# A change to a kernel

A Trainium2 kernel in raw Bass. Each change is traced through the code before it is run; then its result is given, and at the end why.

## The inputs

From the reference program:

~~~python
D_MODEL = 2048
BATCH = 1
SEQ = 256
DEPTH = 2
HEAD_DIM = 128
DN_HEADS = 6
DN_CONV = 4
DN_CHUNK = 64
POOL_WINDOWS = (2, 4, 8, 16)
POOL_GROUPS = 4
POOL_GROUP_DIM = 128
SWA_HEADS = 6
SWA_KV_HEADS = 2
SWA_WINDOW = 128
SWA_BLOCK = 128
ROPE_THETA = 10000.0
D_FF = 5632
FFN_CONV = 3
NORM_EPS = 1e-6
DN_W = DN_HEADS * HEAD_DIM
POOL_W = POOL_GROUPS * POOL_GROUP_DIM
SWA_W = SWA_HEADS * HEAD_DIM
SWA_KV_W = SWA_KV_HEADS * HEAD_DIM
MIX_W = DN_W + POOL_W + SWA_W
IN_SIZES = (3 * DN_W, DN_W, DN_HEADS, DN_HEADS, POOL_W, SWA_W, SWA_KV_W, SWA_KV_W)
IN_W = int(sum(IN_SIZES))
IN_OFFSETS = tuple(int(v) for v in np.cumsum(IN_SIZES)[:-1])
kernel_name = "hybrid_parallel_heads_deltanet_pool_swa"
_drawn_inputs = setup_inputs
def setup_inputs(seed: int = 0) -> dict:
    key = jax.random.key(seed)
    ks = jax.random.split(key, 24)
    f32 = jnp.float32
    def nrm(k, shape, scale):
        return jax.random.normal(k, shape, f32) * scale
    def gain(k, shape):
        return 1.0 + 0.02 * jax.random.normal(k, shape, f32)
    x = jax.random.normal(ks[0], (BATCH, SEQ, D_MODEL), f32)
    offs = jax.random.randint(ks[1], (BATCH, 1), 0, 1024)
    positions = (offs + jnp.arange(SEQ)[None, :]).astype(jnp.int32)
    dt = jnp.exp(jax.random.uniform(ks[2], (DEPTH, DN_HEADS), f32, math.log(1e-3), math.log(1e-1)))
    return {
        "x": x,
        "positions": positions,
        "norm_mix_pre": gain(ks[3], (DEPTH, D_MODEL)),
        "w_in": nrm(ks[4], (DEPTH, D_MODEL, IN_W), D_MODEL ** -0.5),
        "dn_conv_w": nrm(ks[5], (DEPTH, DN_CONV, 3 * DN_W), DN_CONV ** -0.5),
        "dn_a_log": jnp.log(jax.random.uniform(ks[6], (DEPTH, DN_HEADS), f32, 1.0, 16.0)),
        "dn_dt_bias": dt + jnp.log(-jnp.expm1(-dt)),
        "dn_norm_w": gain(ks[7], (DEPTH, HEAD_DIM)),
        "pool_w": nrm(ks[8], (DEPTH, POOL_GROUPS, POOL_GROUP_DIM, POOL_GROUP_DIM), POOL_GROUP_DIM ** -0.5),
        "pool_scale": gain(ks[9], (DEPTH, POOL_W)),
        "swa_sinks": nrm(ks[10], (DEPTH, SWA_HEADS), 1.0),
        "w_out": nrm(ks[11], (DEPTH, MIX_W, D_MODEL), MIX_W ** -0.5),
        "norm_mix_post": gain(ks[12], (DEPTH, D_MODEL)),
        "norm_ffn_pre": gain(ks[13], (DEPTH, D_MODEL)),
        "ffn_w_up": nrm(ks[14], (DEPTH, D_MODEL, 2 * D_FF), D_MODEL ** -0.5),
        "ffn_conv_w": nrm(ks[15], (DEPTH, FFN_CONV, 2 * D_FF), FFN_CONV ** -0.5),
        "ffn_conv_b": nrm(ks[16], (DEPTH, 2 * D_FF), 0.01),
        "ffn_w_down": nrm(ks[17], (DEPTH, D_FF, D_MODEL), D_FF ** -0.5),
        "norm_ffn_post": gain(ks[18], (DEPTH, D_MODEL)),
    }
def setup_inputs(seed=0):
    import zlib
    import numpy as np
    out = dict(_drawn_inputs(seed))
    spreads = {}
    factors = {'dn_norm_w': 3.948, 'pool_scale': 3.342, 'ffn_conv_b': 4.825, 'norm_ffn_post': 3.385}
    for name, (base, spread) in spreads.items():
        noise = np.random.default_rng([zlib.crc32(name.encode()), seed]).standard_normal(out[name].shape)
        drawn = base * np.exp(spread * noise) if base else spread * noise
        out[name] = jnp.asarray(drawn.astype(out[name].dtype))
    for name, factor in factors.items():
        out[name] = (out[name] * factor).astype(out[name].dtype)
    return out
~~~

## The kernel

This version passes the check below. Parts that the changes do not touch are left out, as marked.

~~~python
from contextlib import ExitStack
import concourse.bass as bass
import itertools
import numpy as np
from concourse import mybir
F32 = mybir.dt.float32
F32R = mybir.dt.float32r
I32 = mybir.dt.int32
ALU = mybir.AluOpType
ACT = mybir.ActivationFunctionType
AX = mybir.AxisListType
P = 128
D = 2048
T = 256
# ... lines 15 to 19 left out
DN_TILES = 3 * DN_H
# ... lines 21 to 25 left out
SWA_H, SWA_KV = 6, 2
REP = SWA_H // SWA_KV
# ... lines 28 to 38 left out
COL_SV = COL_SK + SWA_KV * HD
# ... lines 40 to 46 left out
HEAD = [(COL_SK, 40), (COL_SV, 42), (COL_SQ, 0), (COL_SQ + 256, 2), (COL_SQ + 512, 4)]
# ... lines 48 to 50 left out
OUT_ROWS = [10, 12, 14, 0, 2, 6, 8, 4]
# ... lines 52 to 55 left out
            + [(kind, x) for x in range(EARLY) for kind in (("k0", "k1") if x < SOON else ("k0", "k1", "c3"))]
            + [(kind, x) for x in range(EARLY, 8) for kind in ("k0", "k1", "c2", "c3")])
LAST = ((0, 0), (0, 1), (0, 2), (1, 0), (1, 1), (0, 3), (1, 2), (1, 3))
X_REST = {12: 5, 14: 6, 16: 7}
X_FREE = [2, 2, 2, 2, 3]
X_ACT = {6: 0, 7: 1, 8: 2, 9: 3, 10: 4}
X_DVE = {5: 0, 6: 1, 7: 2, 8: 3, 9: 4}
BANKS = (((2, 3, 0, 4), (6, 7, 1, 5)), ((1, 5, 0, 2), (6, 7, 3, 4)))
TURNED = tuple([(a, 0), (b, 0)] + [(bank, n) for bank in rest for n in range(2)]
               for a, b, rest in ((1, 0, (5, 6, 7, 3, 4, 6, 7)), (0, 4, (3, 6, 7, 1, 5, 6, 7))))
ALL_PLACES = {n: n for n in range(16)}
FILL_SWA = dict(scores=8, turned=4, out=4)
FILL_FULL = dict(turned=8, normed=2, products=2, n_turned=1, residual=(1, 1, 1, 1, 1), step=(1, 1, 1, 1, 2), uw=2,
                 states=(0.5, 0.5, 0.5, 0.5), steps=(0.5, 0.5, 0.5), out=2.5, end=0)
FILL_LAST = dict(turned=7, normed=2, products=2, n_turned=1, residual=(1, 1, 1, 1, 1), step=(1, 1, 1, 1, 1), uw=2,
# ... lines 71 to 82 stand in the diff
R_FC = R_ONE
R_FB = R_FC + FFN_TAPS * 2 * FT
R_ALL = R_FB + 2 * FT
FROWS = R_ALL - R_ONE
C_ID, C_U, C_LS, C_BD = 0, P, 2 * P, 3 * P
C_SWA = 4 * P
C_COR = C_SWA + 3 * P
C_INVF = C_COR + NPOOL * 16
C_SGN = C_INVF + 1
C_ALL = C_SGN + 1
def constants():
    c = np.zeros((P, C_ALL), np.float32)
    i, j = np.arange(P)[:, None], np.arange(P)[None, :]
    same = (i // CH) == (j // CH)
# ... lines 97 to 110 left out
def trunk(nc, a, out):
    with ExitStack() as ctx:
# ... lines 113 to 115 left out
        def sem(name):
            if name not in used:
                used[name] = ctx.enter_context(nc.semaphore(name))
            return used[name]
# ... lines 120 to 130 left out
        scr = sb("scratch", [P, 18, 512])
        const = sb("const", [P, C_ALL])
        cos_t = sb("cos_t", [P, T])
# ... lines 134 to 139 left out
        gate_g = sb("gate_g", [P, 7, 4])
# ... lines 141 to 148 left out
        ps = ctx.enter_context(nc.psum_tensor("ps", [P, 8, 512], F32))
# ... lines 150 to 153 left out
        inv_pair = inv_rms[:].unsqueeze(1).broadcast_to([P, 2, T])
        h_tok = scr[:, 0:8, :].rearrange("p a (b n) -> p (a b n)", b=1).rearrange("p (t d) -> p t d", t=TT)
        w_post = scr[:, 8:12, :]
        squares = scr[:, 12:16, :]
        y_ab = scr[:, 16:18, :].rearrange("p a (b n) -> p a b n", b=2)
        half = scr[:, 0:2, :].rearrange("p a (b n) -> p a b n", b=2)
        summed = scr[:, 2:4, :].rearrange("p a (b n) -> p a b n", b=2)
        (q_s, k_s, v_s, z_s, attn, _, _, kbeg, kdec, vb, pw, resid, u_m, e1, e2, vs, gb, eg_row) = (
            scr[:, i, :] for i in range(18))
        inv, o_m, low_m = v_s, e1, e1
        v_new, state = vs[:, 0:256], vs[:, 256:512]
        wq = scr[:, 5:7, :].rearrange("p a (m n) -> p (a m) n", m=2).rearrange("p m (c n) -> p m c n", c=4)
        w_of, qd_of = wq[:, :, 0:4:3, :], wq[:, :, 1:3, :]
        RESID_BANKS, STEP_BANKS = (3, 2), (6, 5)
        def chunk(ap, c):
            return mats(ap)[CH * c:CH * (c + 1), :, CH * c:CH * (c + 1)]
        def places(i, c):
            n = (5 - 2 * c) * CH
            flat_scr = scr[:, :, :].rearrange("p a n -> p (a n)")[:, i * 512 + CH * c:i * 512 + CH * c + 2 * n]
            return flat_scr.rearrange("p (h b n) -> p h b n", h=2, n=CH)[:, :, 0:3:2, :]
        def halves(ap):
# ... lines 175 to 181 stand in the diff
        rows2 = act_t[:, T_DN + 1:T_DN + 4, :].rearrange("p a n -> p (a n)").rearrange("p (l b n) -> p l b n", l=DEPTH, b=3)
        flat = act_t[:, T_QKV:T_Z, :].rearrange("p a n -> p (a n)")
        win = [flat[:, i * NPOOL * (T + 16):(i + 1) * NPOOL * (T + 16)].rearrange("p (g n) -> p g n", g=NPOOL)
               for i in range(2)]
        def mats(ap):
            return ap.rearrange("p (m n) -> p m n", m=4)
        def over(vec4):
            return vec4.unsqueeze(2).broadcast_to([P, 4, P])
        w_in = a["w_in"].rearrange("l (k p) n -> l p k n", p=P)
        w_up = a["ffn_w_up"].rearrange("l (k p) n -> l p k n", p=P)
        w_out = a["w_out"].rearrange("l (k p) n -> l p k n", p=P)
        w_down = a["ffn_w_down"].rearrange("l (k p) n -> l p k n", p=P)
        raw_a = raw[:, :, :].rearrange("p s (k n) -> p s k n", n=256)
        raw_b = raw[:, :, :].rearrange("p s (k n) -> p s k n", n=D)
# ... lines 196 to 251 left out
        def gates_act(act, l):
# ... lines 253 to 255 left out
            act.activation(gtmp[:, 1], gtmp[:, 1], ACT.Exp, scale=-1.0)
            act.activation(gtmp[:, 2], ba[:, :, 0:DN_H].rearrange("p t h -> p h t"), ACT.Exp, scale=-1.0)
# ... lines 258 to 266 left out
        def swa_act(act, l, kv, more, last, begin):
            v = l * SWA_KV + kv + 1
            act.wait_ge(sem("v_turned"), v)
            act.activation(v_tok, ps[:, 2, 0:T], ACT.Copy).then_inc(sem("v_tok_ready"), 1)
# ... lines 271 to 281 left out
            for i in range(REP):
                ins = act.activation(prob_t[:, i, :], ps[:, 5 + i, 0:3 * P], ACT.Copy)
# ... lines 284 to 289 left out
        def pool_act(act, l):
            act.wait_ge(sem("pool_mixed"), l + 1)
            for g in range(NPOOL):
                ins = act.activation(act_t[:, T_POOL + g, :], ps[:, 3 + 3 * (g // 2), (g % 2) * T:(g % 2 + 1) * T],
                                     ACT.Copy, scale=par_all[:, l, R_PS + g:R_PS + g + 1])
            ins.then_inc(sem("pool_out"), 1)
        def silu_qkv(act, l, g, ahead=0, parts=(0, 1, 2)):
            bufs = ((0, T_QKV), (1, T_QKV + DN_H), (2, T_QKV + 2 * DN_H))
            hold(act, sem("dn_tapped"), l * 9 + 3 * g + (3 * ahead + parts[-1] + 1))
            for dst, t0 in (bufs[i] for i in parts):
                two = act_t[:, bass.ds(2 * g + (2 * ahead + t0), 2), :].rearrange("p a (t c n) -> p a t c n", t=2, c=2)
                act.activation(places(dst, 0), two[:, :, :, 0, :], ACT.Silu)
                act.activation(places(dst, 1), two[:, :, :, 1, :], ACT.Silu).then_inc(sem("dn_silued"), 1)
        def delta_act(act, l, g, more, begin, ahead, last=False):
            v = l * NG + g + 1
            act.wait_ge(sem("kv_turned"), 2 * v - 1)
            act.wait_ge(sem("o_turned"), v)
            act.activation(e2, ps[:, 3, :], ACT.Square).then_inc(sem("k_squared"), 1)
            for c in range(2):
                act.activation(halves(e1)[:, :, 1 - c, :], halves(q_s)[:, :, c, :],
                               ACT.Square).then_inc(sem("q_squared"), 1)
            act.wait_ge(sem("delta_out"), v)
            hold(act, sem("evacuated"), l * A_PAIRS + 4 * g + (P_GROUP + 4 + 2))
# ... lines 313 to 320 stand in the diff
            act.activation(eg_row, ps[:, 2, :], ACT.Exp).then_inc(sem("eg_spread"), 1)
            more(3, 4)
            more(5)
            for k in range(5):
                act.wait_ge(sem("residual"), 5 * v - 4 + k)
                for c in range(2):
                    act.activation(chunk(resid, c), chunk(ps[:, RESID_BANKS[c], :], c),
                                   ACT.Copy).then_inc(sem("resid_copied"), 1)
                if k == 0:
                    begin(0)
# ... lines 331 to 336 stand in the diff
                act.preload_act_table_set("silu_and_others")
            act.wait_ge(sem("attn_ready"), v)
            ahead((0, 1))
            begin(2)
            more(12, 13)
            ahead((2,))
            act.wait_ge(sem("o_done"), v)
            for c in range(2):
                r = slice(CH * (1 - c), CH * (2 - c))
                act.activation(e2[r, :], ps[r, state_bank(c), :], ACT.Square).then_inc(sem("o_squared"), 1)
            for c in range(2):
                r = slice(CH * (1 - c), CH * (2 - c))
                act.activation(o_m[r, :], ps[r, state_bank(c), :], ACT.Copy).then_inc(sem("o_copied"), 1)
            more(14, 15)
        def gate_x_dve(dve, l):
            dve.drain()
            dve.tensor_tensor(gtmp[:, 0], ba[:, :, DN_H:NBA].rearrange("p t h -> p h t"),
                              heads_all[:, l, 1, :].unsqueeze(2).broadcast_to([P, DN_H, TT]), ALU.add)
            dve.drain().then_inc(sem("gate_x"), 1)
        def gates_dve(dve, l):
# ... lines 357 to 359 left out
            dve.tensor_scalar(gtmp[:, 2], gtmp[:, 2], 1.0, None, ALU.add)
            dve.drain()
            dve.tensor_tensor(gtmp[:, 0], gtmp[:, 0], gtmp[:, 1], ALU.add)
            dve.reciprocal(gate[:, 2], gtmp[:, 2])
            dve.drain()
            dve.scalar_tensor_tensor(gate[:, 0], gtmp[:, 0], -1.0,
                                     heads_all[:, l, 0, :].unsqueeze(2).broadcast_to([P, DN_H, TT]), ALU.mult, ALU.mult)
            dve.drain().then_inc(sem("gate_g_ready"), 1)
        def decays_dve(dve, l):
            dve.wait_ge(sem("gate_summed"), l + 1)
            dve.tensor_copy(gate[:, 1].rearrange("p h t -> p (h t)"), ps[:, 7, 0:12])
            dve.drain()
            dve.tensor_tensor(gtmp[:, 3].rearrange("p h t -> p (h t)"), ps[:, 7, 12:24],
                              gate[:, 1].rearrange("p h t -> p (h t)"), ALU.subtract)
            dve.drain().then_inc(sem("gate_sums"), 1)
        def rope_dve(dve, l, kv):
            q3 = act_t[:, T_SQ + 3 * kv:T_SQ + 3 * kv + 3, :]
            k1 = act_t[:, T_SK + kv:T_SK + kv + 1, :]
# ... lines 378 to 389 stand in the diff
            dve.scalar_tensor_tensor(prob, ps[:, 3:6, 0:3 * P], QSCALE,
                                     const[:, C_SWA:C_SWA + 3 * P].unsqueeze(1).broadcast_to([P, REP, 3 * P]),
                                     ALU.mult, ALU.add)
            dve.drain()
            dve.tensor_reduce(soft[:, 0, :, 0], prob[:, :, 0:P], AX.X, ALU.max)
            dve.tensor_reduce(soft[:, 0, :, 1], prob[:, :, P:3 * P], AX.X, ALU.max)
            dve.drain()
            sinks = heads_all[:, l, 2, 3 * kv:3 * kv + 3].unsqueeze(2).broadcast_to([P, REP, 2])
            dve.tensor_tensor(soft[:, 0], soft[:, 0], sinks, ALU.max)
            dve.drain()
            dve.tensor_scalar(soft[:, 1], soft[:, 0], -1.0, None, ALU.mult)
            dve.tensor_tensor(soft[:, 2], sinks, soft[:, 0], ALU.subtract)
            dve.drain().then_inc(sem("max_ready"), 1)
            more(0)
            taps(-1)
            dve.wait_ge(sem("exps_done"), v)
            dve.tensor_tensor(soft[:, 3], soft[:, 3], soft[:, 2], ALU.add)
            dve.drain()
            dve.reciprocal(soft[:, 3], soft[:, 3])
            dve.drain()
            for b, sl in ((0, slice(0, P)), (1, slice(P, 3 * P))):
                n = P * (b + 1)
                dve.tensor_tensor(prob[:, :, sl], prob[:, :, sl],
                                  soft[:, 3, :, b].unsqueeze(2).broadcast_to([P, REP, n]), ALU.mult)
# ... lines 414 to 421 stand in the diff
            dve.tensor_copy(act_t[:, T_SQ + 3 * kv:T_SQ + 3 * kv + 2, :].rearrange("p a n -> p (a n)"), ps[:, 3, :])
            dve.tensor_copy(act_t[:, T_SQ + 3 * kv + 2, :], ps[:, 4, 0:T])
            dve.drain().then_inc(sem("swa_out"), 1)
            more(6, 7)
        def delta_dve(dve, l, g, more, sums, taps, windowed=None):
            v = l * NG + g + 1
            last = windowed is not None
            dve.drain()
            dve.tensor_copy(gate_g[:], gate[:, :, bass.ds(2 * g, 2), :].rearrange("p v h t -> p v (h t)"))
            dve.drain()
            G, GC, BETA, EG, KD = (gate_g[:, i, :] for i in range(5))
            dve.tensor_copy(mats(gb), over(G)).then_inc(sem("g_spread"), 1)
            dve.wait_ge(sem("k_squared"), v)
            dve.tensor_reduce(vec[:, 1, :], mats(e2), AX.X, ALU.add)
            dve.tensor_tensor(vec[:, 6, :], BETA, EG, ALU.mult)
            dve.drain()
# ... lines 438 to 444 stand in the diff
            dve.drain()
# ... lines 446 to 451 stand in the diff
            dve.drain().then_inc(sem("scaled"), 1)
            more(1)
            dve.wait_ge(sem("gc_rows"), v)
            dve.tensor_tensor(mats(gb), mats(ps[:, 2, :]), over(GC), ALU.subtract)
            dve.drain()
            dve.tensor_scalar(e1, gb, 0.0, None, ALU.max)
            dve.tensor_scalar(e2, gb, 0.0, None, ALU.min)
            dve.drain().then_inc(sem("decay_arg"), 1)
            dve.tensor_scalar(vec[:, 4, :], ps[:, 5, 0:4], -2.0 * EPS * HD, EPS * EPS * HD, ALU.mult, ALU.add)
            more(2)
            dve.wait_ge(sem("decayed"), v)
            for m in range(4):
                em = mats(e1)[:, m, :]
                dve.scalar_tensor_tensor(em, em, vec[:, 10, m:m + 1], lower, ALU.mult, ALU.mult)
# ... lines 466 to 469 left out
            dve.tensor_tensor(mats(low_m), ident.unsqueeze(1).broadcast_to([P, 4, P]), mats(pw), ALU.subtract)
            dve.wait_ge(sem("n_turned"), v)
            dve.tensor_tensor(mats(inv), mats(ps[:, 5, :]), ident.unsqueeze(1).broadcast_to([P, 4, P]),
                              ALU.add).then_inc(sem("inv_ready"), 2)
# ... lines 474 to 476 left out
            dve.tensor_tensor(mats(e2), mats(e2), upper.unsqueeze(1).broadcast_to([P, 4, P]), ALU.mult)
# ... lines 478 to 481 left out
                if 1 <= k < DN_TAPS:
                    taps(0, (k,))
                dve.wait_ge(sem("inv_product"), 5 * v - 4 + k)
                for c in range(2):
                    dve.scalar_tensor_tensor(chunk(inv, c), chunk(inv, c), 2.0, chunk(ps[:, STEP_BANKS[c], :], c),
                                             ALU.mult, ALU.subtract).then_inc(sem("inv_ready"), 1)
                dve.drain()
                if k == 0:
                    dve.drain()
                    dve.wait_ge(sem("qk_done"), v)
                    dve.tensor_tensor(attn, ps[:, 7, :], e2, ALU.mult).then_inc(sem("attn_ready"), 1)
                if last and k == 1:
                    sums(1, 1)
            more(9)
# ... lines 496 to 503 stand in the diff
            dve.wait_ge(sem("u_copied"), v)
            for n in range(4):
                t, c = n // 2, n % 2
                for h in range(2):
                    m, b = 2 * h + t, c ^ h
                    r = slice(CH * b, CH * (b + 1))
                    dve.wait_ge(sem("ws_done"), 8 * v - 7 + 2 * n + h)
                    dve.tensor_tensor(v_new[r, h * P:(h + 1) * P], mats(u_m)[r, m, :],
                                      mats(ps[r, state_bank(b), :])[:, m, :],
                                      ALU.subtract).then_inc(sem("v_new_ready"), 1)
                if last and n == 0:
                    more(11)
                if not last and n < 3:
                    taps(2, (1 + n,))
                if not last and n == 3:
                    more(11)
                if n < 3:
                    for h in range(2):
                        dve.wait_ge(sem("state_add"), 6 * v - 5 + 2 * n + h)
                        sh = state[:, h * P:(h + 1) * P]
                        dve.scalar_tensor_tensor(sh, sh, gate_g[:, 5 + (c ^ h), 2 * h + t:2 * h + t + 1],
                                                 ps[:, 3 + 4 * h, 0:P], ALU.mult,
                                                 ALU.add).then_inc(sem("state_ready"), 1)
# ... lines 527 to 531 left out
            dve.tensor_reduce(vec[:, 8, :], mats(e2), AX.X, ALU.add)
            dve.drain()
            dve.scalar_tensor_tensor(vec[:, 8, :], vec[:, 8, :], 1.0 / HD, vec[:, 4, :], ALU.mult, ALU.add)
# ... lines 535 to 538 left out
            dve.tensor_tensor(mats(o_m), mats(o_m), over(vec[:, 9, :]), ALU.mult).then_inc(sem("o_ready"), 1)
# ... lines 540 to 547 left out
                                     ALU.mult, ALU.mult)
            dve.drain().then_inc(sem("delta_out"), 1)
        def gates_pe(pe, l):
            pe.wait_ge(sem("gate_g_ready"), l + 1)
            gm = gate[:, 0].rearrange("p h t -> p (h t)")
            chunk0, chunk1 = (block[:, CH * c:CH * c + 1].broadcast_to([P, P]) for c in range(2))
            for i, w in enumerate((upper, block, chunk0, chunk1)):
                ins = pe.matmul(ps[:, 7, 12 * i:12 * (i + 1)], w, gm, start=True, stop=True)
            ins.then_inc(sem("gate_summed"), 1)
        def swa_pe(pe, l, kv, more):
            v = l * SWA_KV + kv + 1
            pe.wait_ge(sem("swa_out"), v)
            pe.wait_ge(sem("evacuated"), l * A_PAIRS + 5)
            for t in range(TT):
                ins = pe.transpose(ps[:, 2, t * P:(t + 1) * P], act_t[:, T_SV + kv, t * P:(t + 1) * P], ident)
# ... lines 563 to 570 stand in the diff
                hold(pe, sem("gate_exp"), l + 1)
            pe.wait_ge(sem("p_ready"), v)
            for i in range(REP):
                for b in range(3):
                    ins = pe.transpose(ps[:, 5 + i, b * P:(b + 1) * P], prob[:, i, b * P:(b + 1) * P], ident)
            ins.then_inc(sem("p_turned"), 1)
            more(FILL_SWA["turned"])
            pe.wait_ge(sem("v_tok_ready"), v)
            pe.wait_ge(sem("prob_t_ready"), v)
            for i in range(REP):
                bank, c = 3 + i // 2, (i % 2) * T
                pt = prob_t[:, i, :]
                pe.matmul(ps[:, bank, c:c + P], v_tok[:, 0:P], pt[:, 0:P], start=i != 1, stop=True,
                          skip_group_check=True)
                pe.matmul(ps[:, bank, c + P:c + T], v_tok[:, 0:P], pt[:, P:2 * P], start=False, stop=False,
# ... lines 586 to 597 left out
        def delta_pe(pe, l, g, more, fill, tail=None, begin=False):
            def four(bank, w, r):
                w, r = mats(w), mats(r)
# ... lines 601 to 609 left out
            def turn(bank, src):
                for m in range(4):
                    ins = pe.transpose(ps[:, bank, m * P:(m + 1) * P], mats(src)[:, m, :], ident)
                return ins
            v = l * NG + g + 1
            def turn_kv(v):
                for i, src in enumerate((k_s, v_s)):
                    pe.wait_ge(sem("dn_silued"), 4 * v - 2 + i)
                    turn(3 + i, src).then_inc(sem("kv_turned"), 1)
# ... lines 619 to 621 left out
            more(fill["turned"])
            pe.wait_ge(sem("q_squared"), 2 * v)
            for m in range(4):
                pe.matmul(ps[:, 5, m:m + 1], mats(e1)[:, m, :], mhalf[:, 0:1], start=True, stop=True)
            pe.wait_ge(sem("g_spread"), v)
            for m in range(4):
                ins = pe.matmul(ps[:, 2, m * P:(m + 1) * P], mats(gb)[:, m, :], upper, start=True, stop=True)
            ins.then_inc(sem("gc_rows"), 1)
            four(6, k_s, k_s).then_inc(sem("kk_done"), 1)
            pe.wait_ge(sem("delta_out"), v)
            four(7, k_s, q_s).then_inc(sem("qk_done"), 1)
            more(fill["normed"])
            more(fill["products"])
            pe.wait_ge(sem("n_ready"), v)
# ... lines 636 to 641 stand in the diff
                more(fill["residual"][k])
                hold(pe, sem("resid_copied"), 10 * v - 8 + 2 * k)
                chunks(STEP_BANKS, resid, inv).then_inc(sem("inv_product"), 1)
                more(fill["step"][k])
            pe.wait_ge(sem("inv_ready"), 12 * v)
            pe.wait_ge(sem("attn_ready"), v)
            four(7, kbeg, inv).then_inc(sem("w_done"), 1)
            for m in range(4):
                for c in range(2):
                    r = slice(CH * c, CH * (c + 1))
                    ins = pe.matmul(ps[r, 5, m * P:(m + 1) * P], chunk(inv, c)[:, m, :], vb[r, m * P:(m + 1) * P],
# ... lines 653 to 658 stand in the diff
                    return slice(CH * (c ^ h), CH * ((c ^ h) + 1))
                for h in range(2):
                    m, b = 2 * h + t, c ^ h
                    pe.wait_ge(sem("state_ready"), 8 * v - 7 + 2 * n + h)
                    pe.matmul(ps[:, state_bank(b), m * P:(m + 1) * P],
                              wq[:, m, 2 * b:2 * b + 2, :].rearrange("p c n -> p (c n)"),
                              state[:, h * P:(h + 1) * P], start=True, stop=False,
                              skip_group_check=True).then_inc(sem("ws_done"), 1)
                more(fill["states"][n])
                hold(pe, sem("v_new_ready"), 8 * v - 7 + 2 * n + 1)
                if n < 3:
                    for h in range(2):
                        m = 2 * h + t
                        pe.matmul(ps[:, 3 + 4 * h, 0:P], kdec[rows_of(h), m * P:(m + 1) * P],
# ... lines 673 to 693 left out
        def param_loads(l):
# ... lines 695 to 703 left out
            rest = [(rows2[p0:p0 + r1 - r0, l, b, :], src[l, r0:r1, :])
                    for src, r0, r1, b, p0 in ((fc, 0, 128, 0, 0), (fc, 128, 256, 1, 0),
                                               (fc, 256, 264, 2, 0), (fb, 0, 88, 2, 8))]
            rest += [(heads_all[:, l, i, :], a[name][at(l), :].broadcast_to([P, DN_H]))
# ... lines 708 to 710 left out
        def _(sp):
# ... lines 712 to 715 left out
            def first_pair(s):
                dst, src = raw_a[:, 1, 4 * s:4 * s + 4, :], w_in[0, :, 4 * s:4 * s + 4, HEAD[0][0]:HEAD[0][0] + 256]
                if s < 3:
                    sp.dma_start(dst, src).then_inc(sem(f"first_in{s}"), 16)
                else:
                    sp.dma_start(dst, src).then_inc(landed[1], 16)
# ... lines 722 to 724 left out
            def pair(l, q, j, dst, src):
                sp.wait_ge(lo_done, l * SUBS + 8 * j + (4 * q if q < 3 else 4 * q + 4))
                sp.dma_start(dst, src).then_inc(landed[slot(l, q)], 16)
# ... lines 728 to 733 left out
            def post_weights(l, name):
                sp.dma_start(w_post.rearrange("p a n -> p (a n)"),
                             a[name][at(l), :].broadcast_to([P, D])).then_inc(sem("post_w_in"), 16)
            for l in range(DEPTH):
                sp.wait_ge(sem("mixed"), l + 1)
                if l == 0:
# ... lines 740 to 743 left out
                    sp.dma_start(scr[:, 0, 0:T].bitcast(I32),
                                 a["positions"].broadcast_to([P, T])).then_inc(sem("pos_in"), 16)
# ... lines 746 to 760 left out
                for u in range(4 * N_OUT):
# ... lines 762 to 764 left out
                    row, to = OUT_ROWS[xp], raw[:, slot(l, q), p * 1024:(p + 1) * 1024]
                    if kind[0] == "k":
                        row += int(kind[1])
                        sp.dma_start(to, w_out[l, :, row, 0:1024]).then_inc(landed[slot(l, q)], 16)
                    else:
                        c = int(kind[1]) * 512
                        sp.dma_start(to.rearrange("p (k n) -> p k n", k=2),
# ... lines 772 to 789 left out
        def _(pool):
            pool.memset(mhalf[:], -0.5).then_inc(sem("mhalf_set"), 1)
            pool.wait_ge(sem("mhalf_set"), 1)
            def root(dst, src, n, of, value, done):
                pool.wait_ge(sem(of), value)
                pool.tensor_tensor(dst, src, mhalf[:, 0:n], ALU.pow).then_inc(sem(done), 1)
# ... lines 796 to 799 left out
            def windows(l):
# ... lines 801 to 805 left out
                pool.tensor_tensor(win[1][:, :, 17:], tiles[:, :, 1:], tiles[:, :, 0:T - 1], ALU.add)
                pool.tensor_copy(win[1][:, :, 16:17], tiles[:, :, 0:1])
                for i in range(1, NPOOL):
                    src, dst = win[i % 2], win[(i + 1) % 2]
                    pool.drain()
                    pool.tensor_tensor(dst[:, i:, 16:], src[:, i:, 16:], src[:, i:, 16 - 2 ** i:16 + T - 2 ** i],
                                       ALU.add)
# ... lines 813 to 829 left out
        def _(act):
# ... lines 831 to 833 left out
            def hi_part(l, q, j, s):
# ... lines 835 to 838 left out
                act.activation(weight_part(w_hi, q, s), raw_part(l, q, s), ACT.Copy).then_inc(hi_done, 1)
            def tile_half(l, q, j, i):
# ... lines 841 to 843 left out
                act.activation(tile_halves(q, i), ps[:, i, T:2 * T], ACT.Copy).then_inc(sem("tile_half"), 1)
# ... lines 845 to 850 left out
            def gate_hi(l):
                act.wait_ge(sem("gates_in"), 16 * l)
                act.activation(gw_hi[:], gw[:], ACT.Copy).then_inc(hi_done, 4)
            def pre_norm(l, f, col, blocks=range(8), sums=True):
                later = {1: (0, 0), 2: (0, 1), 3: (0, 2), 4: (0, 3), 5: (1, 0), 6: (1, 1)}
                for b in blocks:
                    for k in (2 * b, 2 * b + 1):
                        if k < 2 or k % 2 == 0:
                            act.wait_ge(sem("h_turned"), turned_count(l, f, k))
                        act.activation(h_hi[:, k, :], turned(f, k), ACT.Copy,
                                       scale=par_all[:, l, col + k:col + k + 1]).then_inc(sem("h_hi_done"), 1)
# ... lines 862 to 888 left out
            def x_hi(l, q, j, k, subs=None):
                act.wait_ge(sub_used, l * SUBS + 8 * j + (4 * q if subs is None else subs + 4))
                act.activation(h_hi[:, 2 * (q % 2):2 * (q % 2) + 2, :], act_t[:, bass.ds(k, 2), :],
                               ACT.Copy).then_inc(sem("x_hi_done"), 1)
            def out_x_hi(l, xp):
                act.activation(h_hi[:, 2 * xp:2 * xp + 2, :], act_t[:, OUT_TILES[xp]:OUT_TILES[xp] + 2, :],
                               ACT.Copy).then_inc(sem("x_hi_done"), 1)
# ... lines 896 to 904 left out
            for l in range(DEPTH):
                if l == 0:
                    for s in range(4):
# ... lines 908 to 911 left out
                        act.activation(w_hi[:, own(1, s), :], raw[:, 1, s * 1024:(s + 1) * 1024],
                                       ACT.Copy).then_inc(hi_done, 1)
# ... lines 914 to 917 left out
                    act.activation(gw_hi[:], gw[:], ACT.Copy).then_inc(sem("first_gw_hi"), 1)
# ... lines 919 to 923 left out
                for q in range(2, P_GROUP + 1):
# ... lines 925 to 928 left out
                    if q == 2:
                        act.wait_ge(sub_used, sub_count(l, 0))
                        act.activation(gate_half[0:NBA, :], ps[0:NBA, GATE_BANK, T:2 * T],
                                       ACT.Copy).then_inc(sem("gate_half"), 1)
                    if l == 0 and q == 3:
                        act.wait_ge(sem("angle_ready"), 1)
                        act.activation(sin_t[:], scr[:, 1, 0:T], ACT.Sin).then_inc(sem("sined"), 1)
                        act.activation(cos_t[:], scr[:, 1, 0:T], ACT.Sin, scale=0.5).then_inc(sem("sined"), 1)
# ... lines 937 to 941 left out
                    def more(*places):
                        for n in places:
                            hi_part(l, q + (n + 4) // 4, j, n % 4)
                            if n in halves_at:
                                pair, i = halves_at[n]
                                tile_half(l, q + pair, j, i)
                    return more
                def conv_begin(q, tile, count):
                    act.wait_ge(sem("conv_scaled"), l * 9 + count)
                    for i in range(2):
                        ins = act.activation(act_t[:, bass.ds(tile + (T_QKV + i), 1), :].rearrange("p a n -> p (a n)"),
                                             scaled[:, q % 2, i, :], ACT.Copy,
                                             scale=par_all[:, l, bass.ds(tile + (R_DNC + 3 * DN_TILES + i), 1)])
                    ins.then_inc(sem("conv_begun"), 1)
                for kv in range(SWA_KV):
                    q = P_GROUP + 2 * kv
                    def begin(i):
                        if 0 <= 2 * kv + i < 3:
                            conv_begin(q + i, DN_H * (2 * kv + i), 2 * kv + i + 1)
                    def first_silu():
                        if kv + 1 == SWA_KV:
                            act.preload_act_table_set("silu_and_others")
                            act.wait_ge(sem("swa_out"), l * SWA_KV + SWA_KV + 1)
                            silu_qkv(act, l, 0)
                    swa_act(act, l, kv, more_of(q, 0, HALVES_SWA), first_silu, begin)
# ... lines 967 to 970 left out
                def more_last(*places):
                    for place in places:
                        if place in FEW_PLACES:
                            n = FEW_PLACES[place]
                            hi_part(l, P_POOL + (n + 4) // 4, 0, n % 4)
                        if place in HALVES_LAST:
                            pair, i = HALVES_LAST[place]
# ... lines 978 to 995 left out
                def ffn_half(l, j, ab):
                    act.wait_ge(sub_used, sub_count(l, P_UP + ab, j))
                    act.activation(half[:, ab], up_pair(ab, T), ACT.Copy).then_inc(sem("half_out"), 1)
# ... lines 999 to 1026 left out
        def _(dve):
# ... lines 1028 to 1034 left out
            def mean(kind, l, f, t, ssq, ms):
                dve.tensor_reduce(small[:, ssq + 16 + t:ssq + 17 + t], small[:, ssq + 4 * t:ssq + 4 * t + 4], AX.X,
                                  ALU.add)
                dve.drain()
                dve.tensor_scalar(small[:, ms + t:ms + t + 1], small[:, ssq + 16 + t:ssq + 17 + t], 1.0 / D, EPS,
                                  ALU.mult, ALU.add).then_inc(sem(kind + "_ms"), 1)
# ... lines 1041 to 1063 left out
            def update_first(l, f):
                dve.wait_ge(sem("post_rs"), 4 * l + (2 * f + 2))
                for i, name in enumerate(("x_first", "x_new1")):
                    xc = x[:, 1, 256 * i:256 * (i + 1)]
                    dve.scalar_tensor_tensor(xc, h_tok[:, 1, 256 * i:256 * (i + 1)], small[:, 45:46], xc,
                                             ALU.mult, ALU.add).then_inc(sem(name), 1)
            def update(l, f, t, c):
# ... lines 1071 to 1073 left out
                dve.scalar_tensor_tensor(xc, h_tok[:, t, c * 512:(c + 1) * 512], small[:, 44 + t:45 + t], xc,
                                         ALU.mult, ALU.add).then_inc(sem(f"x_new{t}"), 1)
# ... lines 1076 to 1092 left out
            def norm_out(l, f, lo_next):
# ... lines 1094 to 1103 left out
                dve.tensor_reduce(small[:, 21:22], small[:, 4:7], AX.X, ALU.add)
                dve.drain()
                dve.tensor_scalar(small[:, 21:22], small[:, 21:22], 1.0 / D, EPS, ALU.mult, ALU.add)
# ... lines 1107 to 1109 left out
                dve.scalar_tensor_tensor(small[:, 41:42], small[:, 7:8], 1.0 / D, small[:, 21:22], ALU.mult,
                                         ALU.add).then_inc(sem("post_ms"), 1)
# ... lines 1112 to 1153 left out
            def angles():
                dve.wait_ge(sem("const_in"), 16)
                dve.wait_ge(sem("pos_in"), 16)
                pos, ang, turns = scr[:, 2, 0:T], scr[:, 1, 0:T], scr[:, 3, 0:T]
                dve.tensor_copy(pos, scr[:, 0, 0:T].bitcast(I32))
# ... lines 1159 to 1161 left out
                dve.tensor_scalar(turns, ang, 1.0 / (2 * np.pi), MAGIC, ALU.mult, ALU.add)
# ... lines 1163 to 1165 left out
                for part in TWO_PI:
                    dve.scalar_tensor_tensor(ang, turns, -part, ang, ALU.mult, ALU.add)
                    dve.drain()
                dve.tensor_scalar(ang, ang, PI_IN, -PI_IN, ALU.min, ALU.max).then_inc(sem("angle_ready"), 1)
            def turns_of():
                dve.wait_ge(sem("sined"), 2)
                dve.tensor_scalar(sin_t[:], sin_t[:], const[:, C_SGN:C_SGN + 1], None, ALU.mult)
                dve.tensor_tensor(cos_t[:], cos_t[:], cos_t[:], ALU.mult)
                dve.drain()
                dve.tensor_scalar(cos_t[:], cos_t[:], -2.0, 1.0, ALU.mult, ALU.add)
# ... lines 1176 to 1184 left out
            for l in range(DEPTH):
# ... lines 1186 to 1194 left out
                def tile_sum(q, j, i, dst):
                    dve.wait_ge(sem("tile_half"), tile_count(l, q, j, i))
                    dve.tensor_tensor(dst, ps[:, i, 0:T], tile_halves(q, i), ALU.add).then_inc(sem("tile_out"), 1)
# ... lines 1198 to 1207 left out
                for i, (_, tile) in enumerate(HEAD):
# ... lines 1209 to 1212 left out
                    if i == 0:
# ... lines 1214 to 1216 left out
                        dve.tensor_tensor(gate_rows[0:NBA, :], ps[0:NBA, GATE_BANK, 0:T], gate_half[0:NBA, :], ALU.add)
# ... lines 1218 to 1227 left out
                    if l == 0 and i == 2:
                        turns_of()
                        late_params()
                    if i == 1:
                        if l == 0:
                            dve.wait_ge(sem("params_in"), LATE_PARAMS)
                        dve.wait_ge(sem("gates_turned"), l + 1)
                        for h in range(2):
                            dve.tensor_copy(ba[:, :, h::2],
                                            ps[:, 7, 64 + h * TT * NBA:64 + (h + 1) * TT * NBA].rearrange(
                                                "p (t n) -> p t n", t=TT)[:, :, h::2])
                        gate_x_dve(dve, l)
                    if i == 2:
                        gates_dve(dve, l)
# ... lines 1242 to 1247 stand in the diff
                            lo_part(l, q + (n + 4) // 4, j, n % 4)
                            if n in sums_at:
                                sums(*sums_at[n])
                    return more
                def conv_taps(q, j, tile, begun, some=(1, 2, 3)):
                    if 1 in some:
                        dve.wait_ge(sem("conv_begun"), l * 9 + begun)
                    for k in some:
                        if k > 1:
                            dve.drain()
                        for i in range(2):
                            y = act_t[:, bass.ds(tile + (T_QKV + i), 1), k:T].rearrange("p a n -> p (a n)")
                            tap = par_all[:, l, bass.ds(tile + (R_DNC + (3 - k) * DN_TILES + i), 1)]
                            ins = dve.scalar_tensor_tensor(y, scaled[:, q % 2, i, 0:T - k], tap, y,
                                                           ALU.mult, ALU.add)
                    if DN_TAPS - 1 in some:
                        ins.then_inc(sem("dn_tapped"), 1)
                for kv in range(SWA_KV):
                    q = P_GROUP + 2 * kv
                    def sums(pair, i):
                        if 2 * kv + pair < 3:
# ... lines 1269 to 1271 left out
                    def taps(i):
                        if 0 <= 2 * kv + i < 3:
                            conv_taps(q + i, 0, DN_H * (2 * kv + i), 2 * kv + i + 1)
                    swa_dve(dve, l, kv, more_of(q, 0, SUMS_SWA, sums), sums, taps)
# ... lines 1276 to 1295 left out
                def more_last(*places):
                    for place in places:
                        if place in FEW_LATER:
                            n = FEW_LATER[place]
# ... lines 1300 to 1316 left out
                def taps(l, j, ab):
                    dve.wait_ge(sem("half_out"), l * N_UP + 2 * j + (ab + 1))
                    dve.tensor_tensor(summed[:, ab], up_pair(ab, 0), half[:, ab],
                                      ALU.add).then_inc(sem("evacuated"), 1)
# ... lines 1321 to 1323 left out
                    for i in range(2):
                        dve.tensor_scalar(y_ab[:, ab, i, :], summed[:, ab, i, :],
                                          par_all[:, l, bass.ds(2 * j + (R_FC + 2 * 2 * FT + ab * FT + i), 1)],
                                          par_all[:, l, bass.ds(2 * j + (R_FB + ab * FT + i), 1)], ALU.mult, ALU.add)
                    for k in range(1, FFN_TAPS):
                        dve.drain()
                        for i in range(2):
                            y = y_ab[:, ab, i, k:T]
                            ins = dve.scalar_tensor_tensor(
                                y, summed[:, ab, i, 0:T - k],
                                par_all[:, l, bass.ds(2 * j + (R_FC + (2 - k) * 2 * FT + ab * FT + i), 1)], y,
                                ALU.mult, ALU.add)
# ... lines 1336 to 1362 left out
        def _(pe):
# ... lines 1364 to 1435 left out
            def keep_clock(dst, count):
                any_col = mhalf[:, 0:1].broadcast_to([P, P])
# ... lines 1438 to 1477 left out
            def spread_rms(l, f):
                pe.wait_ge(sem("pre_rs"), 4 * l + (2 * f + 2))
                for t in range(TT):
                    ins = pe.matmul(ps[:, RMS_BANK, t * P:(t + 1) * P], small[:, 52 + t:53 + t].broadcast_to([P, P]),
# ... lines 1482 to 1598 left out
            for l in range(DEPTH):
# ... lines 1600 to 1612 left out
                    def more(count):
                        for n in itertools.islice(left, int(2 * count)):
                            quarter_a(l, q + n // 16, j, n // 4 % 4, n % 4)
                    return more
                for kv in range(SWA_KV):
                    swa_pe(pe, l, kv, more_of(P_GROUP + 2 * kv, 0, 16))
# ... lines 1619 to 1623 left out
                    def more(count):
                        for n in itertools.islice(left, int(2 * count)):
                            if n < 32:
                                quarter_a(l, P_POOL + n // 16, 0, n // 4 % 4, n % 4)
                            else:
                                out_quarter(l, (n - 32) // 4, n // 2 % 2, n % 2)
# ... lines 1630 to 1663 left out
~~~

## The check

Each version is built for the chip and then run in the instruction-level simulator with its race detector on. The run must end, and the outputs must be finite and agree with the reference within bounds. A version can fail by a data race, a semaphore race, a deadlock, NaN or inf, wrong values, a read of memory that it has not written, or a refusal by the build. The simulator fills memory that was never written with NaN and refuses most reads of bytes that still belong to an earlier tile.

## Change 1, to the kernel above

~~~diff
--- before.py
+++ after.py
@@ -71,12 +71,12 @@
                  states=(0.5, 0.5, 0.5, 0.5), steps=(0.5, 0.5, 0.5), out=2.5, end=2)
 HALVES_SWA = {1: (0, 0), 3: (0, 1), 5: (1, 0), 7: (1, 1)}
 HALVES_FULL = {1: (0, 0), 2: (0, 1), 5: (1, 0), 7: (1, 1), 9: (2, 0), 11: (2, 1), 13: (3, 0), 15: (3, 1)}
-HALVES_LAST = {1: (0, 0), 4: (0, 1), 6: (1, 0), 7: (1, 1)}
+HALVES_LAST = {1: (0, 0), 3: (0, 1), 6: (1, 0), 7: (1, 1)}
 SUMS_SWA = {3: (0, 1), 5: (1, 0), 7: (1, 1)}
 SUMS_FULL = {1: (0, 0), 2: (0, 1), 5: (1, 0), 6: (1, 1), 8: (2, 0), 11: (3, 0), 15: (3, 1)}
 SUMS_LAST = {1: (0, 0), 5: (1, 0)}
-FEW_LATER = {0: 0, 1: 1, 3: 2, 4: 3, 5: 4, 7: 5, 8: 6, 9: 7, 10: 8, 11: 9, 12: 10, 14: 11, 15: 12}
-FEW_PLACES = {0: 0, 1: 1, 3: 2, 4: 3, 6: 4, 8: 5, 9: 6, 10: 7, 11: 8, 12: 9, 13: 10, 14: 11, 15: 12}
+FEW_LATER = {0: 0, 1: 1, 2: 2, 4: 3, 5: 4, 7: 5, 8: 6, 9: 7, 10: 8, 11: 9, 12: 10, 14: 11, 15: 12}
+FEW_PLACES = {0: 0, 1: 1, 2: 2, 4: 3, 6: 4, 8: 5, 9: 6, 10: 7, 11: 8, 12: 9, 13: 10, 14: 11, 15: 12}
 R_PRE, R_FFN, R_DNC, R_PS = 0, KT, 2 * KT, 2 * KT + DN_TAPS * DN_TILES
 R_DNW = R_PS + NPOOL
 R_ONE = R_DNW + 1
@@ -175,7 +175,8 @@
             return ap.rearrange("p (m c n) -> p m c n", m=4, c=2)
         def state_bank(c):
             return 2 if c else 6
-        rope_x, roped = scr[:, 0:2, :].rearrange("p a (b n) -> p (a b) n", n=T), scr[:, 2:4, :].rearrange("p a (b n) -> p (a b) n", n=T)
+        rope_x, roped = ([scr[:, i:i + 2, :].rearrange("p a (b n) -> p (a b) n", n=T) for i in two]
+                         for two in ((0, 14), (2, 12)))
         v_tok = scr[:, 5, 0:T]
         prob, prob_t = scr[:, 6:9, 0:3 * P], scr[:, 9:12, 0:3 * P]
         rows1 = act_t[:, T_DN, :].rearrange("p (l n) -> p l n", l=DEPTH)
@@ -313,8 +314,13 @@
             act.activation(z_s, act_t[:, bass.ds(2 * g + T_Z, 2), :].rearrange("p a n -> p (a n)"),
                            ACT.Silu).then_inc(sem("dn_silued"), 1)
             act.preload_act_table_set("exp_and_others")
-            more(0, 1)
-            more(2)
+            more(0)
+            act.wait_ge(sem("g_spread"), v)
+            for m in range(4):
+                ins = act.activation(mats(kdec)[:, m, :], mats(ps[:, 3, :])[:, m, :], ACT.Copy,
+                                     scale=gate_g[:, 4, m:m + 1])
+            ins.then_inc(sem("kdec_made"), 1)
+            more(1, 2)
             act.wait_ge(sem("decay_arg"), v)
             act.activation(e1, e1, ACT.Exp, scale=-1.0)
             act.activation(e2, e2, ACT.Exp).then_inc(sem("decayed"), 1)
@@ -331,6 +337,9 @@
                 more(6 + k)
             begin(1)
             more(11)
+            act.wait_ge(sem("w_done"), v)
+            act.activation(w_of, ps[:, 7, :].rearrange("p (m c n) -> p m c n", m=4, c=2),
+                           ACT.Copy).then_inc(sem("w_copied"), 1)
             act.wait_ge(sem("uw_done"), v)
             act.activation(u_m, ps[:, 5, :], ACT.Copy).then_inc(sem("u_copied"), 1)
             if not last:
@@ -378,12 +387,12 @@
             dve.drain()
             for src, c0, n in ((q3, 0, 3), (k1, 3, 1)):
                 for to, of in ((0, 64), (64, 0)):
-                    dve.tensor_tensor(rope_x[to:to + 64, c0:c0 + n, :], src[of:of + 64],
+                    dve.tensor_tensor(rope_x[kv][to:to + 64, c0:c0 + n, :], src[of:of + 64],
                                       sin_t[of:of + 64, :].unsqueeze(1).broadcast_to([64, n, T]), ALU.mult)
-                dve.tensor_tensor(roped[:, c0:c0 + n, :], src, cos_t[:].unsqueeze(1).broadcast_to([P, n, T]),
+                dve.tensor_tensor(roped[kv][:, c0:c0 + n, :], src, cos_t[:].unsqueeze(1).broadcast_to([P, n, T]),
                                   ALU.mult)
             dve.drain()
-            dve.tensor_tensor(roped, roped, rope_x, ALU.add).then_inc(sem("roped"), 1)
+            dve.tensor_tensor(roped[kv], roped[kv], rope_x[kv], ALU.add).then_inc(sem("roped"), 1)
         def swa_dve(dve, l, kv, more, sums, taps):
             v = l * SWA_KV + kv + 1
             dve.wait_ge(sem("scores_done"), v)
@@ -414,8 +423,6 @@
             dve.drain().then_inc(sem("p_ready"), 1)
             sums(0, 0)
             more(1, 2, 3)
-            if kv + 1 < SWA_KV:
-                rope_dve(dve, l, kv + 1)
             more(4, 5)
             taps(0)
             dve.wait_ge(sem("pv_done"), v)
@@ -438,7 +445,6 @@
             dve.tensor_scalar(vec[:, 1, :], vec[:, 1, :], EPS, None, ALU.add)
             dve.drain().then_inc(sem("k_ms"), 1)
             more(0)
-            dve.tensor_tensor(mats(kdec), mats(ps[:, 3, :]), over(KD), ALU.mult)
             dve.wait_ge(sem("k_rs"), v)
             dve.tensor_tensor(vec[:, 2, :], vec[:, 3, :], vec[:, 3, :], ALU.mult)
             dve.tensor_tensor(vec[:, 7, :], BETA, vec[:, 3, :], ALU.mult)
@@ -446,6 +452,7 @@
             dve.tensor_tensor(vec[:, 6, :], vec[:, 6, :], vec[:, 2, :], ALU.mult)
             dve.scalar_tensor_tensor(vec[:, 10, :], BETA, -1.0, vec[:, 2, :], ALU.mult, ALU.mult)
             dve.drain()
+            dve.wait_ge(sem("kdec_made"), v)
             dve.tensor_tensor(mats(kbeg), mats(ps[:, 3, :]), over(vec[:, 6, :]), ALU.mult)
             dve.wait_ge(sem("kv_turned"), 2 * v)
             dve.tensor_tensor(mats(vb), mats(ps[:, 4, :]), over(vec[:, 7, :]), ALU.mult)
@@ -496,8 +503,6 @@
             taps(1)
             dve.memset(state, 0.0)
             more(10)
-            dve.wait_ge(sem("w_done"), v)
-            dve.tensor_copy(w_of, ps[:, 7, :].rearrange("p (m c n) -> p m c n", m=4, c=2))
             dve.drain().then_inc(sem("state_ready"), 2)
             if not last:
                 sums(2, 1)
@@ -563,8 +568,8 @@
             ins.then_inc(sem("v_turned"), 1)
             pe.wait_ge(sem("roped"), v)
             for i in range(REP):
-                pe.matmul(ps[:, 3 + i, 0:P], roped[:, i, 0:P], roped[:, 3, 0:P], start=True, stop=True)
-                ins = pe.matmul(ps[:, 3 + i, P:3 * P], roped[:, i, P:T], roped[:, 3, :], start=True, stop=True)
+                pe.matmul(ps[:, 3 + i, 0:P], roped[kv][:, i, 0:P], roped[kv][:, 3, 0:P], start=True, stop=True)
+                ins = pe.matmul(ps[:, 3 + i, P:3 * P], roped[kv][:, i, P:T], roped[kv][:, 3, :], start=True, stop=True)
             ins.then_inc(sem("scores_done"), 1)
             more(FILL_SWA["scores"])
             if kv == 0:
@@ -636,6 +641,7 @@
             pe.wait_ge(sem("eg_spread"), v)
             turn(5, pw).then_inc(sem("n_turned"), 1)
             more(fill["n_turned"])
+            pe.wait_ge(sem("kdec_made"), v)
             for k in range(5):
                 hold(pe, sem("inv_ready"), 12 * v - 10 + 2 * k)
                 chunks(RESID_BANKS, inv, low_m).then_inc(sem("residual"), 1)
@@ -653,6 +659,7 @@
                                     start=m == 0, stop=True, skip_group_check=True)
             ins.then_inc(sem("uw_done"), 1)
             more(fill["uw"])
+            pe.wait_ge(sem("w_copied"), v)
             for n in range(4):
                 t, c = n // 2, n % 2
                 def rows_of(h):
@@ -1242,6 +1249,8 @@
                     if i == 3:
                         rope_dve(dve, l, 0)
                         decays_dve(dve, l)
+                    if i == 4:
+                        rope_dve(dve, l, 1)
                 def more_of(q, j, sums_at, sums):
                     def more(*places):
                         for n in places:
~~~

### Trace

**Step 1. Hunks in order.**
- Place tables: `HALVES_LAST` moves (0,1) from place 4 to 3. `FEW_LATER` and `FEW_PLACES` move n=2 from place 3 to 2.
- `rope_x`, `roped` become pairs: kv 0 in `scr` 0:2 and 2:4, kv 1 in 14:16 and 12:14.
- `delta_act`: ACT makes `kdec` (`scr` 8) from bank 3 with scale `gate_g[:, 4]`, new semaphore `kdec_made`. `more(0,1)`, `more(2)` become `more(0)`, `more(1,2)`.
- `delta_act`: ACT copies `w_of` (in `scr` 5:7) from bank 7, new semaphore `w_copied`.
- `rope_dve` indexes by kv. Its kv 1 call leaves `swa_dve` and goes to HEAD pass `i == 4`.
- `delta_dve`: the `kdec` product and the `w_of` copy with its `w_done` wait go; a `kdec_made` wait precedes `kbeg`.
- `swa_pe` indexes `roped[kv]`; `delta_pe` waits on `kdec_made` and `w_copied`.

**Step 2. Are the kv 1 rope inputs ready at `i == 4`?** `HEAD` evacuates SK tiles at i=0, SV at 1, SQ 0-1 at 2, SQ 2-3 at 3, SQ 4-5 at 4. kv 1 needs SQ 3, 4, 5 and SK 1, the last pair arriving in pass 4. The call sits where `if i == 3` has its own, and `rope_dve` opens with `dve.drain()`, so the engine's own writes have landed. `turns_of()` ran at i=2 in layer 0. The kv 0 output copy writes only `T_SQ+0..2`, so it cannot spoil kv 1.

**Step 3. Who else uses `scr` 12:16 between pass 4 and the kv 1 scores?** In the views, 12 is `u_m`, 13 `e1`, 14 `e2`, 15 `vs`, and 12:16 is `squares`. SWA uses 5 (`v_tok`), 6:9 (`prob`), 9:12 (`prob_t`): no overlap. `squares` feeds sums that lead through the mean and `pre_rs` to `inv_rms`; the writing lines are left out, but tiles normalised by that value cannot precede its sums. The first later writers are `e1` and `e2` on ACT, after `kv_turned`; that is a PE increment later in program order than `scores_done`, and the Trainium skill's TensorE page says matmuls start and finish in program order. So the reads of `roped[1]` are over, and the rope writes themselves reach ACT through `roped` and PE.

**Step 4. Semaphore `roped`.** DVE increments once in pass 3 and once in pass 4: layer 0 gives 1, 2; layer 1 gives 3, 4. PE waits 1, 2, 3, 4 by `v`. One engine increments in order. No ambiguity.

**Step 5. Did the removed rope call supply a needed drain in `swa_dve`?** It ran only for `kv + 1 < SWA_KV`, so kv 0 alone. The kv 1 trip already ran `sums(0, 0)`, `more(1, 2, 3)`, `more(4, 5)`, `taps(0)` with no rope between; with `2*1+0 < 3` the pair 0 conv is live there. Also `taps(0)` waits `conv_begun`, which follows `conv_scaled`. Nothing depended on the drain.

**Step 6. `kdec` on ACT: operands.** Is `KD` index 4, and is it landed? `G, GC, BETA, EG, KD` are `gate_g` 0 to 4. DVE copies `gate_g`, drains, then the `gb` copy increments `g_spread`; ACT waits `g_spread >= v`. The column order is (h t), m = 2h+t, the same as `over(KD)`. A [P,1] fp32 scale, a PSUM source and an SBUF destination are legal on ScalarE. The next group's write to `gate_g` comes after DVE has passed `kdec_made` for this one.

**Step 7. Bank 3.** Could ACT and another engine meet there? PE's k transposes are complete at `kv_turned 2v-1`, which ACT waited. DVE's remaining read is `kbeg`, behind `kdec_made`. PE's next write to bank 3 is `chunks(RESID_BANKS...)` with (3,2), behind the new PE wait. The fence on each side is printed.

**Step 8. `scr` 8 reuse.** In later groups, ACT has waited `delta_out v`, so DVE finished the previous group, having waited all six `state_add`, the PE reads of `kdec`. For layer 1 group 0 (v=4), `delta_out` may be met by layer 0 alone; the danger is then `prob` slot 8. PE transposed `prob` before `kv_turned`, in program order, and DVE's `prob` writes preceded `p_ready`. Ordered too.

**Step 9. `w_of` and bank 7.** ACT waits `w_done v`, then copies with the operand shapes DVE used, [P,4,2,64] each side. PE's state products into `ps[:, 3 + 4*h]`, bank 7 for h=1, and its `wq` reads follow `pe.wait_ge(sem("w_copied"), v)`. The `attn` read of bank 7 by DVE precedes `attn_ready`, which precedes `w_done`. Prior readers of the `w_of` bytes include PE products of the previous group or SWA, complete before `w_done`. The `state_ready` increment of 2 stays, now covering only DVE's memset.

**Step 10. Deadlock through `kdec_made`.** ACT reaches it after `more(0)` and `g_spread`. DVE's own `more(0)` precedes its wait; the low part of n=0 already needs that high part. `g_spread` is earlier on DVE. PE's wait is after all fills up to `n_turned`. No cycle.

**Step 11. Deadlock through `w_copied`.** PE now waits for ACT's `more(11)` before `states[0]`. Quarters issued by then, full group: 2·(8+2+2+1+5+6+2) = 52. Place 11 wants half (2,1), third pair, 48 quarters. Last group: 2·(7+2+2+1+5+5+2) = 48; place 11 is n=8. If a high part needs the sub four back, that is sub 8, 36 quarters. The ring definition `own` is left out, so this rests on that reading, with room to spare. ACT's `w_done` wait is earlier than `uw_done`, which it waited anyway.

**Step 12. Moved places in the last group.** Every key of `FEW_PLACES` is called: 0; 1,2; 3,4; 5; 6..10; 11; 12..15. DVE calls 2 visibly. Order of n is unchanged, so counts stay. n=2 now precedes ACT's `decay_arg` wait: it wants about sub 2, 12 quarters, and `turned=7` gives 14. Half (0,1) at place 3 wants 16; `normed` and `products` take PE to 22 before `n_ready`, so it never needs the decay result. DVE's low n=2 at place 2 comes after `decay_arg` was incremented. Clear.

**Step 13. Weighing.** No fault was found. The riskiest new access is ACT's read of bank 3 for `kdec` beside DVE and PE, closed by `kdec_made` before `kbeg` and before the residual loop; next are the slots 12:16, closed by PE order into `kv_turned`. The remaining doubt lies in the ring lines left out. The forecast is a pass.

Verdict before the run: it passes the check (chance of passing: 88 in 100).

### Result

The version passed the check. It also gave the right result on a Trainium2 chip.

## Why change 1 passed

A near version failed with a data race:

~~~text
PsumBankConflict: PSUM bank conflict (core 0): DVE READ(ps) and the earlier Activation READ(ps) both use PSUM bank 3, partitions 0-31, and nothing orders them: the earlier instruction is Activation instruction #143 and engine DVE is only synchronized with Activation instructions through #137.
Prior Instruction I-846 : ACT Activation out=[dt.float32@scratch_set+4480:[[9216, 128], [1, 128]]] in=[dt.float32@ps_set+1920:[[4096, 128], [1, 128]], 0, dt.float32@gate_g_set+19:[[28, 128], [1, 1]], 0] func=ActivationFunctionType.Copy  update:S[kdec_made]++1
[cut]
~~~

From that version to this one:

~~~diff
--- before.py
+++ after.py
@@ -315,5 +315,5 @@
                            ACT.Silu).then_inc(sem("dn_silued"), 1)
             act.preload_act_table_set("exp_and_others")
-            more(0, 1)
+            more(0)
             act.wait_ge(sem("g_spread"), v)
             for m in range(4):
@@ -321,5 +321,5 @@
                                      scale=gate_g[:, 4, m:m + 1])
             ins.then_inc(sem("kdec_made"), 1)
-            more(2)
+            more(1, 2)
             act.wait_ge(sem("decay_arg"), v)
             act.activation(e1, e1, ACT.Exp, scale=-1.0)
@@ -453,4 +453,5 @@
             dve.scalar_tensor_tensor(vec[:, 10, :], BETA, -1.0, vec[:, 2, :], ALU.mult, ALU.mult)
             dve.drain()
+            dve.wait_ge(sem("kdec_made"), v)
             dve.tensor_tensor(mats(kbeg), mats(ps[:, 3, :]), over(vec[:, 6, :]), ALU.mult)
             dve.wait_ge(sem("kv_turned"), 2 * v)
~~~

The riskiest place is PSUM bank 3, which two engines now read in the same phase. ACT makes `kdec` with four `act.activation(mats(kdec)[:, m, :], mats(ps[:, 3, :])[:, m, :], ACT.Copy, ...)`, while DVE still forms `kbeg` from `mats(ps[:, 3, :])`. Before the change DVE made both products, so its own queue kept those two reads apart.

The line that keeps it right is `dve.wait_ge(sem("kdec_made"), v)` directly before the `kbeg` product. The fourth activation carries the increment, so DVE starts only after ACT has finished with the bank. On PE's side, `pe.wait_ge(sem("kdec_made"), v)` stands before the residual loop, whose `RESID_BANKS` are (3, 2).

The near version lacks the DVE wait. Its message names a DVE read and an earlier Activation read of bank 3, partitions 0-31; the prior instruction writes `scratch_set+4480` and updates `kdec_made`, so it is the last of the four copies. DVE was synchronised with ACT only through #137, before #143. The message does not name the DVE instruction; `kbeg` is the likely one. The move of `more(1)` adds no order between the two reads.

The rule is in the message and in the Trainium skill's PSUM page: two engines on one bank and quadrant collide, reads against reads included.

The trace in hindsight. Step 7 decided it: `kdec_made` before `kbeg` and before PE's residual products, the very wait the near version lacks. Step 13 ranked that access first.

Step 11's counts hold. By the `w_copied` wait the full group has issued turned 8, normed 2, products 2, n_turned 1, residual 5, step 6 and uw 2, which is 26, doubled 52; that sum holds. The last group's 2·(7+2+2+1+5+5+2) is 48, which holds as well. So no number there is wrong.

Steps 11 and 12 rested on the left-out ring lines, step 3 partly on left-out `squares` lines. The clean run settles the deadlock doubt for this version.

To carry over. When one of two products read from the same PSUM bank moves to another engine, check that a semaphore orders the two reads, since read against read on one bank and quadrant is already a conflict.
